# A change to a kernel

A Trainium2 kernel in Tile for eight cores. Each change is traced through the code before it is run; then its result is given, and at the end why.

## The inputs

From the reference program:

~~~python
D_MODEL = 2048
BATCH = 1
SEQ = 512
DEPTH = 1
NORM_EPS = 1e-6
N_BRANCH = 4
BRANCH_WIDTH = D_MODEL // 2
NUM_BUCKETS = 32
MAX_DISTANCE = 128
A_QK_DIM = 64
A_V_DIM = 2 * A_QK_DIM
A_HEADS = BRANCH_WIDTH // A_V_DIM
A_WIDTH = A_HEADS * A_V_DIM
Q_BLOCK = 128
B_HEAD_DIM = 64
B_HEADS = BRANCH_WIDTH // B_HEAD_DIM
B_KV_HEADS = B_HEADS // 4
B_WIDTH = B_HEADS * B_HEAD_DIM
WINDOW = 128
C_HEAD_DIM = 64
C_HEADS = BRANCH_WIDTH // C_HEAD_DIM
C_WIDTH = C_HEADS * C_HEAD_DIM
C_GROUPS = 2
C_STATE = 128
C_CONV = 4
CHUNK = 128
C_CONV_CH = C_WIDTH + 2 * C_GROUPS * C_STATE
D_WIDTH = BRANCH_WIDTH
D_CONV = 31
IN_SPLITS = (
    2 * A_HEADS * A_QK_DIM, 2 * A_HEADS * A_QK_DIM, A_WIDTH, A_WIDTH,
    B_WIDTH, B_KV_HEADS * B_HEAD_DIM, B_KV_HEADS * B_HEAD_DIM, B_WIDTH,
    C_CONV_CH, C_HEADS, C_WIDTH,
    2 * D_WIDTH, D_WIDTH,
    N_BRANCH * D_MODEL,
)
N_IN = sum(IN_SPLITS)
kernel_name = "hybrid_diffattn_swa_ssd_conformer"
_first_inputs = setup_float32
~~~

The reference program's inputs, by name, type and shape, before any split over the cores:

~~~text
x: bfloat16 [1, 512, 2048]
norm_w: bfloat16 [1, 2048]
w_in: bfloat16 [1, 2048, 20496]
diff_lambda: bfloat16 [1, 4, 64]
diff_subln_w: bfloat16 [1, 128]
swa_sinks: bfloat16 [1, 16]
ssd_conv_w: bfloat16 [1, 4, 1536]
ssd_conv_b: bfloat16 [1, 1536]
ssd_dt_bias: bfloat16 [1, 16]
ssd_a_log: bfloat16 [1, 16]
ssd_d: bfloat16 [1, 16]
ssd_norm_w: bfloat16 [1, 1024]
conf_conv_w: bfloat16 [1, 31, 1024]
conf_conv_b: bfloat16 [1, 1024]
conf_ln_w: bfloat16 [1, 1024]
conf_ln_b: bfloat16 [1, 1024]
w_branch: bfloat16 [1, 4, 1024, 2048]
w_out: bfloat16 [1, 2048, 2048]
rel_bias: bfloat16 [32, 24]
final_norm_w: bfloat16 [2048]
~~~

## The kernel

This version passes the check below.

~~~python
import math
import ml_dtypes
import numpy as np
import concourse.bass as bass
from concourse import mybir
BF = mybir.dt.bfloat16
F32 = mybir.dt.float32
F16 = mybir.dt.float16
E = mybir.EngineType
ACT = mybir.ActivationFunctionType
OP = mybir.AluOpType
AX = mybir.AxisListType
NEG = -1.0e30
GROUPS = [list(range(8))]
ALL8 = ("core_a", "core_b", "hbm")
O_AQ, O_AK, O_AV, O_AG = 0, 1024, 2048, 3072
O_BQ, O_BK, O_BV, O_BG = 4096, 5120, 5376, 5632
O_CX, O_CB, O_CC, O_DT, O_CZ = 6656, 7680, 7936, 8192, 8208
O_DV, O_DGT, O_DG, O_MG = 9232, 10256, 11280, 12304
def input_shard_spec():
    return {
        "w_branch": (None, None, None, ALL8),
        "conf_conv_w": (None, None, ALL8),
        "conf_conv_b": (None, ALL8),
        "conf_ln_w": (None, ALL8),
        "conf_ln_b": (None, ALL8),
        "ssd_norm_w": (None, ALL8),
        "swa_sinks": (None, ALL8),
        "ssd_dt_bias": (None, ALL8),
        "ssd_a_log": (None, ALL8),
        "ssd_d": (None, ALL8),
    }
def _bucket(d):
    n = np.maximum(d, 0)
    nf = np.maximum(n, 1).astype(np.float32)
    large = 16 + (np.log(nf / np.float32(16)) / np.float32(math.log(8.0)) * np.float32(16)).astype(np.int32)
    large = np.minimum(large, 31)
    return np.where(n < 16, n, large)
def _onehot(dist, valid):
    m = np.zeros((33, dist.shape[0]), np.float32)
    b = _bucket(dist)
    for v in range(dist.shape[0]):
        m[b[v] if valid[v] else 32, v] = 1.0
    return m
def kernel(tc, ins, outs):
    nc = tc.nc
    bf = ml_dtypes.bfloat16
    ar = np.arange(128)
    eye = np.eye(128, dtype=np.float32)
    dA = 511 - np.arange(640)
    dB = 255 - np.arange(384)
    cb_np = np.concatenate([eye, eye[::-1], np.where(ar[None, :] < ar[:, None], NEG, 0.0), np.ones((128, 128))], axis=1)
    c_bf = nc.inline_tensor(cb_np.astype(bf), name="c_bf")
    c2_np = np.zeros((128, 1280), np.float32)
    c2_np[0:33, 0:1024] = np.concatenate([_onehot(dA, dA >= 0), _onehot(dB, (dB >= 0) & (dB < 128))], axis=1)
    c2_np[:, 1024:1152] = ar[:, None] <= ar[None, :]
    c2_np[:, 1152:1280] = ar[:, None] % 64 == ar[None, :] % 64
    c_2 = nc.inline_tensor(c2_np.astype(bf), name="c_2")
    selg = np.zeros((2, 8), np.float32)
    selg[0, :4] = 1.0
    selg[1, 4:] = 1.0
    c_sel = nc.inline_tensor(selg, name="c_sel")
    x, w_in = ins["x"], ins["w_in"]
    out = outs[0]
    pid = nc.sync.partition_id()
    gid = nc.gpsimd.partition_id()
    stt = nc.vector.scalar_tensor_tensor
    mm = nc.tensor.matmul
    from contextlib import ExitStack
    with ExitStack() as es:
        cst = es.enter_context(tc.sbuf_pool(name="cst", bufs=1))
        wp = es.enter_context(tc.sbuf_pool(name="wp", bufs=9))
        sb = es.enter_context(tc.sbuf_pool(name="sb", bufs=1))
        sb2 = es.enter_context(tc.sbuf_pool(name="sb2", bufs=2))
        pj = es.enter_context(tc.psum_pool(name="pj", bufs=2))
        pa = es.enter_context(tc.psum_pool(name="pa", bufs=1))
        px = es.enter_context(tc.psum_pool(name="px", bufs=4))
        dr = es.enter_context(tc.tile_pool(name="dr", bufs=1, space=bass.MemoryType.DRAM))
        xts = [sb.tile([128, 2048], BF, name="xt", tag="x4", bufs=4) for _ in range(4)]
        xv = x[0].rearrange("(t p) d -> p t d", p=128)
        for t in range(4):
            nc.sync.dma_start(out=xts[t][:], in_=xv[:, t, :])
        cbf = cst.tile([128, 512], BF, name="cbf")
        nc.scalar.dma_start(out=cbf[:], in_=c_bf[:, :])
        ident, jrev, mneg, ones_bf = cbf[:, 0:128], cbf[:, 128:256], cbf[:, 256:384], cbf[:, 384:512]
        nwr = cst.tile([16, 128], BF, name="nwr")
        nc.scalar.dma_start(out=nwr[:], in_=ins["norm_w"][0].rearrange("(k p) -> k p", p=128))
        wv = w_in[0].rearrange("(k p) n -> p k n", p=128)
        prow = cst.tile([46, 128], BF, name="prow")
        nc.gpsimd.memset(prow[:], 0.0)
        small = [(prow[0:31, :], ins["conf_conv_w"][0])]
        for off, r, n in ((pid * 64 + 1024, 1, 64), (pid * 128, 0, 128)):
            small.append((prow[34 + 4 * r:38 + 4 * r, 0:n], ins["ssd_conv_w"][0][:, bass.ds(off, n)]))
            small.append((prow[42 + r:43 + r, 0:n], ins["ssd_conv_b"][:, bass.ds(off, n)]))
        for r, nm in ((31, "conf_conv_b"), (32, "conf_ln_w"), (33, "conf_ln_b"), (44, "diff_subln_w"), (45, "ssd_norm_w")):
            small.append((prow[r:r + 1, :], ins[nm][:, :]))
        hs = cst.tile([128, 4, 2], BF, name="hs")
        for j, nm in ((1, "ssd_dt_bias"), (2, "ssd_a_log"), (0, "swa_sinks"), (3, "ssd_d")):
            small.append((hs[:, j, :], ins[nm][:, :].partition_broadcast(128)))
        tab = cst.tile([33, 3], BF, name="tab")
        small.append((tab[0:32, 0:1], ins["rel_bias"][:, bass.ds(pid, 1)]))
        small.append((tab[0:32, 1:3], ins["rel_bias"][:, bass.ds(pid * 2 + 8, 2)]))
        c2 = cst.tile([128, 1280], BF, name="c2")
        small.append((c2[:], c_2[:, :]))
        lamr = cst.tile([128, 4, 64], BF, name="lamr")
        small.append((lamr[:], ins["diff_lambda"][0].partition_broadcast(128)))
        sel = cst.tile([128, 8], F32, name="sel")
        small.append((sel[:], c_sel[bass.ds(pid // 4, 1), :].partition_broadcast(128)))
        def load(o, i, n=8):
            step = o.shape[1] // n
            for h in range(n):
                nc.sync.dma_start(out=o[:, step * h:step * h + step], in_=i[:, step * h:step * h + step])
                if small:
                    a, b = small.pop(0)
                    nc.sync.dma_start(out=a, in_=b)
        def load_w(col):
            w = wp.tile([128, 16, 128], BF, name="w", tag="w")
            load(w, wv[:, :, bass.ds(col, 128)])
            return w
        def load_mg(b):
            w = wp.tile([128, 16, 256], BF, name="wq", tag="wq", bufs=2)
            load(w, wv[:, :, bass.ds(pid * 256 + (O_MG + b * 2048), 256)])
            return w
        wMG = [load_mg(0)]
        wCM = wp.tile([128, 16, 128], BF, name="w", tag="w")
        load(wCM[:, :, 0:64], wv[:, :, bass.ds(pid * 64 + O_CB, 64)], 4)
        load(wCM[:, :, 64:128], wv[:, :, bass.ds(pid * 64 + O_BK, 64)], 4)
        wCX = load_w(pid * 128 + O_CX)
        wDV, wDG = load_w(pid * 128 + O_DV), load_w(pid * 128 + O_DGT)
        wtm = wp.tile([128, 16, 130], BF, name="wtm", bufs=1)
        nc.sync.dma_start(out=wtm[:, :, 0:2], in_=wv[:, :, bass.ds(pid * 2 + O_DT, 2)])
        load(wtm[:, :, 2:130], wv[:, :, bass.ds(pid * 128 + O_AV, 128)])
        wAQ, wAK, wAG = load_w(pid * 128 + O_AQ), load_w(pid * 128 + O_AK), load_w(pid * 128 + O_AG)
        wCZ = load_w(pid * 128 + O_CZ)
        wMG.append(load_mg(1))
        wBQ, wBG = load_w(pid * 128 + O_BQ), load_w(pid * 128 + O_BG)
        wMG.append(load_mg(2))
        wDg = load_w(pid * 128 + O_DG)
        wMG.append(load_mg(3))
        wb = []
        for b in range(4):
            w = wp.tile([128, 8, 256], BF, name="wb", tag="w")
            load(w, ins["w_branch"][0, b].rearrange("(k p) d -> p k d", p=128), 4)
            wb.append(w)
        wo = {}
        wov = ins["w_out"][0]
        nhalf = cst.tile([128, 1], F32, name="nhalf")
        nc.gpsimd.memset(nhalf[:], -0.5)
        one = cst.tile([128, 1], F32, name="one")
        nc.gpsimd.memset(one[:], 1.0)
        nw = cst.tile([128, 16], F32, name="nw")
        hT = cst.tile([128, 16, 512], BF, name="hT", tag="hT")
        gts = [cst.tile([128, 4, 512], F16, name="gts%d" % d) for d in range(2)]
        pg = [pj.tile([128, 512], F32, name="ps", tag="ps") for _ in range(2)]
        SP = 1600
        sst = [cst.tile([128, 4], F32, name="ss%d" % t) for t in range(4)]
        xns = []
        def sums(t):
            ss = sst[t]
            scr = sb2.tile([128, SP], BF, name="scr", bufs=1)
            scv = sb2.tile([128, 2048 - SP], BF, name="scv", bufs=1)
            nc.scalar.activation(scr[:], xts[t][:, 0:SP], ACT.Square, accum_out=ss[:, 0:1])
            stt(scv[:], xts[t][:, SP:2048], 1.0, xts[t][:, SP:2048], OP.mult, OP.mult, accum_out=ss[:, 1:2])
            stt(ss[:, 2:3], ss[:, 0:1], 2048e-6, ss[:, 1:2], OP.add, OP.add)
            nc.gpsimd.tensor_tensor(ss[:, 3:4], ss[:, 2:3], nhalf[:], OP.pow)
        def norm(t):
            xn = sb2.tile([128, 2048], BF, name="xn", tag="xn")
            nc.vector.tensor_scalar(xn[:], xts[t][:], sst[t][:, 3:4], math.sqrt(2048.0), OP.mult, OP.mult)
            xns.append(xn)
        def flip(t):
            ts = slice(t * 128, t * 128 + 128)
            for k0, n in ((0, 8), (8, 4), (12, 4)):
                pt = px.tile([128, 8, 128], BF, name="pt", tag="x")
                for k in range(n):
                    nc.tensor.transpose(pt[:, k, :], xns[t][:, (k0 + k) * 128:(k0 + k) * 128 + 128], ident)
                if k0 == 8:
                    for k in range(n):
                        nc.scalar.activation(hT[:, k0 + k, ts], pt[:, k, :], ACT.Copy, scale=nw[:, k0 + k:k0 + k + 1])
                else:
                    nc.vector.tensor_tensor(hT[:, k0:k0 + n, ts], pt[:, 0:n, :], nw[:, k0:k0 + n].unsqueeze(2).to_broadcast([128, n, 128]), OP.mult)
        def mg0(t):
            for d in range(2):
                for k in range(16):
                    mm(pg[d][:, t * 128:t * 128 + 128], lhsT=wMG[0][:, k, d * 128:d * 128 + 128], rhs=hT[:, k, t * 128:t * 128 + 128],
                       start=(k == 0), stop=(k == 15))
        with tc.manual_schedule(engines={E.PE, E.DVE, E.Activation, E.Pool}):
            warm = cst.tile([128, 512], BF, name="warm", tag="yall0")
            nc.vector.memset(warm[:], 0.0)
            pw = px.tile([128, 512], F32, name="pw", tag="x")
            for _ in range(11):
                mm(pw[:], lhsT=warm[:, 0:128], rhs=warm[:], start=True, stop=True)
            sums(0)
            pn = px.tile([128, 16], BF, name="pn", tag="x")
            nc.tensor.transpose(pn[:], nwr[:], ident[0:16, 0:16])
            nc.vector.tensor_copy(nw[:], pn[:])
            norm(0)
            sums(1)
            norm(1)
            flip(0)
            sums(2)
            flip(1)
            norm(2)
            sums(3)
            flip(2)
            norm(3)
            mg0(0)
            flip(3)
            mg0(1)
            mg0(2)
            mg0(3)
        for d in range(2):
            nc.scalar.activation(gts[d][:, 0, :], pg[d][:], ACT.Tanh, scale=0.5)
        ohc = c2[0:33, 0:1024]
        nc.gpsimd.memset(tab[32:33, :], NEG)
        utri = cst.tile([128, 128], F32, name="utri")
        p2 = cst.tile([128, 128], F32, name="p2")
        ones_f = cst.tile([128, 128], F32, name="ones_f")
        nc.gpsimd.memset(ones_f[:], 1.0)
        pp = px.tile([128, 46], BF, name="pp", tag="x")
        nc.tensor.transpose(pp[:], prow[:], ident[0:46, 0:46])
        par = cst.tile([128, 46], F32, name="par")
        nc.vector.tensor_copy(par[:], pp[:])
        parh = cst.tile([128, 46], F32, name="parh")
        nc.vector.tensor_scalar(parh[:], par[:], 0.5, None, OP.mult)
        wA = cst.tile([128, 1], F32, name="wA")
        nc.vector.tensor_scalar(wA[:], par[:, 44:45], 0.5 * 0.8, None, OP.mult)
        hsf = cst.tile([128, 4, 2], F32, name="hsf")
        nsink = cst.tile([128, 2], F32, name="nsink")
        dskf = cst.tile([128, 1], F32, name="dskf")
        aneg = cst.tile([128, 2], F32, name="aneg")
        nlam = cst.tile([128, 1], F32, name="nlam")
        TA = cst.tile([128, 512], BF, name="TA")
        TB = cst.tile([128, 2, 256], BF, name="TB")
        def small2():
            nc.vector.tensor_copy(hsf[:], hs[:])
            nc.vector.tensor_scalar(nsink[:], hsf[:, 0, :], -1.0, None, OP.mult)
            for h in range(2):
                nc.vector.tensor_copy(dskf[64 * h:64 * h + 64, :], hsf[64 * h:64 * h + 64, 3, h:h + 1])
            nc.vector.tensor_copy(utri[:], c2[:, 1024:1152])
            nc.vector.tensor_copy(p2[:], c2[:, 1152:1280])
            nc.scalar.activation(aneg[:], hsf[:, 2, :], ACT.Exp)
            lp = cst.tile([128, 2, 64], F32, name="lp")
            lv = lamr[:].rearrange("p (a b) d -> p a b d", b=2)
            nc.vector.tensor_tensor(lp[:], lv[:, :, 0, :], lv[:, :, 1, :], OP.mult)
            ls = cst.tile([128, 2], F32, name="ls")
            nc.vector.tensor_reduce(ls[:], lp[:], axis=AX.X, op=OP.add)
            le = cst.tile([128, 2], F32, name="le")
            nc.scalar.activation(le[:], ls[:], ACT.Exp)
            stt(nlam[:], le[:, 1:2], -0.2, le[:, 0:1], OP.add, OP.subtract)
            gv = dr.tile([3, 1024], BF, name="gv")
            gsb = sb2.tile([3, 1024], BF, name="gsb", tag="xn")
            for j in range(2):
                pb = px.tile([3, 512], F32, name="pb", tag="x")
                mm(pb[:], lhsT=tab[:], rhs=ohc[:, j * 512:j * 512 + 512], start=True, stop=True)
                nc.scalar.copy(gsb[:, j * 512:j * 512 + 512], pb[:])
            nc.gpsimd.dma_start(out=gv[:], in_=gsb[:])
            def overlap(row, col, n):
                a = gv[row:row + 1, col:col + n]
                return bass.AP(a.tensor, a.offset, [[1, 128], [1, n]])
            nc.gpsimd.dma_start(out=TA[:], in_=overlap(0, 0, 512))
            for h in range(2):
                nc.gpsimd.dma_start(out=TB[:, h, :], in_=overlap(1 + h, 640, 256))
        done = set()
        bg = []
        def drain(n):
            for _ in range(min(n, len(bg))):
                bg.pop(0)()
        def ptile(name, w, evac):
            ps = pj.tile([128, 512], F32, name="ps", tag="ps")
            for k in range(16):
                mm(ps[:], lhsT=w[:, k, :], rhs=hT[:, k, :], start=(k == 0), stop=(k == 15))
                if k in (3, 7, 11):
                    drain(1)
                    yield
            evac(ps)
            done.add(name)
            drain(1)
            yield
        def run(g):
            for _ in g:
                pass
        def silu2(dst):
            def f(ps):
                t = sb2.tile([128, 512], F16, name="th", tag="th")
                nc.scalar.activation(t[:], ps[:], ACT.Tanh, scale=0.5)
                stt(dst[:], t[:], 1.0, ps[:], OP.add, OP.mult)
            return f
        def conv4(ps, P, wc, bcol, dst):
            pd = sb2.tile([128, 515], BF, name="pd", tag="pd")
            nc.gpsimd.memset(pd[:, 0:3], 0.0)
            nc.scalar.copy(pd[0:P, 3:515], ps[0:P, :])
            u = [sb2.tile([128, 512], F32, name="cu%d" % i, tag="f2", bufs=6) for i in range(2)]
            nc.vector.tensor_scalar(u[0][0:P], pd[0:P, 0:512], parh[0:P, wc:wc + 1], parh[0:P, bcol:bcol + 1], OP.mult, OP.add)
            for q in range(1, 4):
                stt(u[q % 2][0:P], pd[0:P, q:q + 512], parh[0:P, wc + q:wc + q + 1], u[(q + 1) % 2][0:P], OP.mult, OP.add)
            t = sb2.tile([128, 512], F16, name="th", tag="th")
            nc.scalar.activation(t[0:P], u[1][0:P], ACT.Tanh)
            stt(dst[0:P, :], t[0:P], 1.0, u[1][0:P], OP.add, OP.mult)
        cml = sb.tile([128, 512], BF, name="cml")
        cg = cst.tile([128, 8, 512], BF, name="cg", tag="yall3")
        bckv = sb.tile([128, 4, 512], BF, name="bckv", tag="x4", bufs=4)
        cBC, kvT = bckv[:, 0:2, :], bckv[:, 2:4, :]
        def allgather(dst, src):
            with tc.collective(replica_groups=GROUPS, shared_outs=[dst], sems=1) as cc:
                inc = cc.remote_dma_broadcast_einops(dst, src, remote_sem=cc.sems[0], repeat="R p f -> S p R f")
                cc.wait_inc(cc.sems[0], inc, acquire=[dst])
        def evCM(ps):
            nc.scalar.copy(cml[64:128, :], ps[64:128, :])
            conv4(ps, 64, 38, 43, cml)
            allgather(cg[:], cml[:])
            cgv = cg[:].rearrange("p (j r) f -> p j r f", j=2)
            for s in range(2):
                nc.gpsimd.dma_start(out=cBC[64 * s:64 * s + 64, :, :], in_=cgv[0:64, :, bass.ds(gid // 4 * 2 + s, 1), :].rearrange("p j r f -> p j (r f)"))
                nc.gpsimd.dma_start(out=kvT[64 * s:64 * s + 64, :, :], in_=cgv[64:128, :, bass.ds(gid // 2, 1), :].rearrange("p j r f -> p j (r f)"))
        cx = sb.tile([128, 512], BF, name="cx")
        run(ptile("CM", wCM, evCM))
        run(ptile("CX", wCX, lambda ps: conv4(ps, 128, 34, 42, cx)))
        dv = sb.tile([128, 512], BF, name="dv")
        hp = sb.tile([128, 30 + 512], BF, name="hp")
        dac2 = sb.tile([128, 2, 512], F32, name="dacc", tag="x4", bufs=4)
        dacc = [dac2[:, i, :] for i in range(2)]
        dc = dacc[0]
        def evDG(ps):
            tg = sb2.tile([128, 512], F16, name="th", tag="th")
            nc.scalar.activation(tg[:], ps[:], ACT.Tanh, scale=0.5)
            nc.gpsimd.memset(hp[:, 0:30], 0.0)
            stt(hp[:, 30:542], tg[:], 1.0, dv[:], OP.add, OP.mult)
            bg.append(lambda: nc.vector.tensor_scalar(dacc[0], hp[:, 0:512], parh[:, 0:1], par[:, 31:32], OP.mult, OP.add))
            for j in range(1, 31):
                bg.append(lambda j=j: stt(dacc[j % 2], hp[:, j:j + 512], parh[:, j:j + 1], dacc[(j + 1) % 2], OP.mult, OP.add))
        run(ptile("DV", wDV, lambda ps: nc.scalar.copy(dv[:], ps[:])))
        run(ptile("DG", wDG, evDG))
        small2()
        vA = sb.tile([128, 4, 128], BF, name="vA")
        vB = sb.tile([128, 4, 64], BF, name="vB")
        dtr = sb.tile([128, 4, 2], F32, name="dtr")
        for t in range(4):
            ps = pj.tile([128, 512], F32, name="ps", tag="ps")
            for k in range(16):
                mm(ps[:, 0:130], lhsT=hT[:, k, t * 128:t * 128 + 128], rhs=wtm[:, k, :], start=(k == 0), stop=(k == 15))
            nc.vector.tensor_tensor(dtr[:, t, :], ps[:, 0:2], hsf[:, 1, :], OP.add)
            nc.scalar.copy(vA[:, t, :], ps[:, 2:130])
            drain(2)
        dta = sb.tile([128, 4, 2], F32, name="dta")
        nc.vector.tensor_scalar(dta[:], dtr[:], -1.0, None, OP.mult)
        nc.vector.tensor_tensor(dta[:], dta[:], dtr[:], OP.min)
        nc.scalar.activation(dta[:], dta[:], ACT.Exp)
        nc.scalar.activation(dta[:], dta[:], ACT.Ln, bias=one[:, 0:1])
        dtt = sb.tile([128, 4, 2], F32, name="dtt")
        stt(dtt[:], dtr[:], 0.0, dta[:], OP.max, OP.add)
        da = sb.tile([128, 4, 2], F32, name="da")
        stt(da[:], dtt[:], -1.0, aneg[:].unsqueeze(1).to_broadcast([128, 4, 2]), OP.mult, OP.mult)
        s2z = sb.tile([128, 512], BF, name="s2z")
        s2a = sb.tile([128, 512], BF, name="s2a")
        s2b = sb.tile([128, 512], BF, name="s2b")
        s2d = sb.tile([128, 512], BF, name="s2d")
        yall = [cst.tile([128, 8, 512], BF, name="yall%d" % b) for b in range(3)]
        stat = sb.tile([128, 3, 4], F32, name="stat")
        statr = sb.tile([128, 8, 12], F32, name="statr")
        def colsum(js):
            p = px.tile([128, 3, 4], F32, name="cs", tag="x")
            for j, src in js:
                for t in range(4):
                    mm(p[:, j, t:t + 1], lhsT=src[:, t * 128:t * 128 + 128], rhs=ones_bf[:, 0:1], start=True, stop=True)
            lo, hi = js[0][0], js[-1][0] + 1
            nc.vector.tensor_copy(stat[:, lo:hi, :], p[:, lo:hi, :])
        ygs = sb.tile([128, 1024], F32, name="ygs", tag="x4", bufs=4)
        yg, sts = ygs[:, 0:512], ygs[:, 512:896].rearrange("p (c n) -> p c n", c=3)
        cB, cC = cBC[:, 0, :], cBC[:, 1, :]
        def mixC():
            pc = px.tile([128, 2, 8], F32, name="pc", tag="x")
            dav = da[:].rearrange("p c h -> p (c h)")
            mm(pc[:, 0, :], lhsT=utri, rhs=dav, start=True, stop=True)
            mm(pc[:, 1, :], lhsT=ones_f, rhs=dav, start=True, stop=True)
            acum = sb.tile([128, 4, 2], F32, name="acum")
            nc.vector.tensor_copy(acum[:].rearrange("p c h -> p (c h)"), pc[:, 0, :])
            dst = sb.tile([128, 4, 2], F32, name="dst")
            nc.vector.tensor_tensor(dst[:].rearrange("p c h -> p (c h)"), pc[:, 1, :], acum[:].rearrange("p c h -> p (c h)"), OP.subtract)
            nc.scalar.activation(dst[:], dst[:], ACT.Exp)
            px1 = px.tile([128, 4, 128], BF, name="px1", tag="x")
            for c in range(4):
                nc.tensor.transpose(px1[:, c, :], cx[:, c * 128:c * 128 + 128], ident)
            xdt = sb.tile([128, 4, 2, 64], BF, name="xdt")
            nc.vector.tensor_tensor(xdt[:].rearrange("p c h q -> p (c h) q"), px1[:].rearrange("p c (h q) -> p (c h) q", h=2),
                                    dtt[:].rearrange("p c h -> p (c h)").unsqueeze(2).to_broadcast([128, 8, 64]), OP.mult)
            xds = sb.tile([128, 4, 2, 64], BF, name="xds")
            nc.vector.tensor_tensor(xds[:].rearrange("p c h q -> p (c h) q"), xdt[:].rearrange("p c h q -> p (c h) q"),
                                    dst[:].rearrange("p c h -> p (c h)").unsqueeze(2).to_broadcast([128, 8, 64]), OP.mult)
            yield
            ea, mt, cme = [], [], []
            ea2 = sb.tile([128, 2, 512], F32, name="ea2", tag="x4", bufs=4)
            decs = []
            for h in range(2):
                pbc = px.tile([128, 4, 128], F32, name="pbc", tag="x")
                for c in range(4):
                    mm(pbc[:, c, :], lhsT=da[:, c, h:h + 1].to_broadcast([128, 128]), rhs=utri, start=True, stop=True)
                e = ea2[:, h, :]
                nc.scalar.activation(e, pbc[:].rearrange("p c l -> p (c l)"), ACT.Exp)
                ea.append(e)
                arg = sb2.tile([128, 4, 128], F32, name="arg", tag="f2", bufs=6)
                nc.vector.tensor_tensor(arg[:], pbc[:], acum[:, :, h:h + 1].to_broadcast([128, 4, 128]), OP.subtract)
                nc.gpsimd.tensor_tensor(arg[:], arg[:], mneg.unsqueeze(1).to_broadcast([128, 4, 128]), OP.add)
                dec = sb2.tile([128, 512], F32, name="dec", tag="f2", bufs=6)
                nc.scalar.activation(dec[:], arg[:].rearrange("p c l -> p (c l)"), ACT.Exp)
                decs.append(dec)
                yield
            pbt = px.tile([128, 4, 128], BF, name="pbt", tag="x")
            for c in range(3):
                nc.tensor.transpose(pbt[:, c, :], cB[:, c * 128:c * 128 + 128], ident)
            bT = sb.tile([128, 3, 128], BF, name="bT")
            nc.scalar.copy(bT[:], pbt[:, 0:3, :])
            pcb = px.tile([128, 512], F32, name="pcb", tag="x")
            for c in range(4):
                mm(pcb[:, c * 128:c * 128 + 128], lhsT=cB[:, c * 128:c * 128 + 128], rhs=cC[:, c * 128:c * 128 + 128], start=True, stop=True)
            for h in range(2):
                m = sb.tile([128, 512], BF, name="mt%d" % h)
                nc.vector.tensor_tensor(m[:], decs[h][:], pcb[:], OP.mult)
                mt.append(m)
                ce = sb.tile([128, 512], BF, name="cme%d" % h)
                nc.gpsimd.tensor_tensor(ce[:], ea[h], cC, OP.mult)
                cme.append(ce)
            yield
            pst = px.tile([128, 3, 128], F32, name="pst", tag="x")
            for c in range(3):
                mm(pst[:, c, :], lhsT=bT[:, c, :], rhs=xds[:, c].rearrange("p h q -> p (h q)"), start=True, stop=True)
            nc.scalar.copy(sts, pst[:])
            prev = sb.tile([128, 2, 128], F32, name="prev")
            prevb = sb.tile([128, 3, 128], BF, name="prevb")
            nc.scalar.copy(prevb[:, 0, :], sts[:, 0, :])
            for c in (1, 2):
                for h in range(2):
                    src = sts[:, 0, 64 * h:64 * h + 64] if c == 1 else prev[:, 0, 64 * h:64 * h + 64]
                    stt(prev[:, c - 1, 64 * h:64 * h + 64], src, ea[h][:, c * 128 + 127:c * 128 + 128], sts[:, c, 64 * h:64 * h + 64], OP.mult, OP.add)
                nc.scalar.copy(prevb[:, c, :], prev[:, c - 1, :])
            while "CZ" not in done:
                yield
            yield
            py = px.tile([128, 512], F32, name="py", tag="x")
            for c in range(4):
                for h in range(2):
                    o = py[64 * h:64 * h + 64, c * 128:c * 128 + 128]
                    mm(o, lhsT=xdt[:, c, h, :], rhs=mt[h][:, c * 128:c * 128 + 128], start=True, stop=(c == 0))
                    if c:
                        mm(o, lhsT=prevb[:, c - 1, 64 * h:64 * h + 64], rhs=cme[h][:, c * 128:c * 128 + 128], start=False, stop=True)
            yc0 = sb2.tile([128, 512], F32, name="yc0", tag="f2", bufs=6)
            stt(yc0[:], cx[:], dskf[:, 0:1], py[:], OP.mult, OP.add)
            stt(yg, yc0[:], 0.5, s2z[:], OP.mult, OP.mult)
            sq = sb2.tile([128, 512], BF, name="sq", tag="pd")
            nc.scalar.activation(sq[:], yg, ACT.Square)
            yield
            colsum([(0, sq)])
            while bg:
                yield
            dcb = sb.tile([128, 512], BF, name="dcb", tag="xds")
            nc.scalar.copy(dcb[:], dc)
            dsq = sb2.tile([128, 512], BF, name="sq", tag="pd")
            nc.scalar.activation(dsq[:], dc, ACT.Square)
            yield
            colsum([(1, dcb), (2, dsq)])
            with tc.collective(replica_groups=GROUPS, shared_outs=[statr[:]], sems=1) as cc:
                inc = cc.remote_dma_broadcast_einops(statr[:], stat[:].rearrange("p a f -> p (a f)"), remote_sem=cc.sems[0], repeat="R p f -> S p R f")
                cc.wait_inc(cc.sems[0], inc, acquire=[statr[:]])
            while "Dg" not in done:
                yield
            rsum = sb.tile([128, 3, 4], F32, name="rsum")
            tmpc = sb.tile([128, 8, 4], F32, name="tmpc")
            nc.vector.tensor_tensor(tmpc[:], statr[:, :, 0:4], sel[:].unsqueeze(2).to_broadcast([128, 8, 4]), OP.mult)
            nc.vector.tensor_reduce(rsum[:, 0, :], tmpc[:].rearrange("p r c -> p c r"), axis=AX.X, op=OP.add)
            nc.vector.tensor_reduce(rsum[:, 1:3, :].rearrange("p a c -> p (a c)"), statr[:, :, 4:12].rearrange("p r c -> p c r"), axis=AX.X, op=OP.add)
            mv = sb.tile([128, 4, 4], F32, name="mv")
            nc.vector.tensor_scalar(mv[:, 0, :], rsum[:, 0, :], 1.0 / 512, 1e-6, OP.mult, OP.add)
            nc.vector.tensor_scalar(mv[:, 2, :], rsum[:, 1, :], 1.0 / 1024, None, OP.mult)
            stt(mv[:, 3, :], mv[:, 2, :], -1.0, mv[:, 2, :], OP.mult, OP.mult)
            stt(mv[:, 1, :], rsum[:, 2, :], 1.0 / 1024, mv[:, 3, :], OP.mult, OP.add)
            nc.vector.tensor_scalar(mv[:, 1, :], mv[:, 1, :], 0.0, 1e-6, OP.max, OP.add)
            rv = sb.tile([128, 3, 4], F32, name="rv")
            nc.gpsimd.tensor_tensor(rv[:, 0:2, :], mv[:, 0:2, :], nhalf[:].unsqueeze(2).to_broadcast([128, 2, 4]), OP.pow)
            nc.vector.tensor_tensor(rv[:, 2, :], mv[:, 2, :], rv[:, 1, :], OP.mult)
            rvh = sb.tile([128, 2, 3, 4], BF, name="rvh")
            nc.vector.tensor_copy(rvh[:, 0], rv[:])
            nc.vector.tensor_tensor(rvh[:, 1], rv[:], rvh[:, 0], OP.subtract)
            yield
            def rowb(j):
                p = px.tile([128, 512], F32, name="gs", tag="x")
                for t in range(4):
                    for i in range(2):
                        mm(p[:, t * 128:t * 128 + 128], lhsT=rvh[:, i, j, t:t + 1].to_broadcast([128, 128]), rhs=ident, start=(i == 0), stop=(i == 1))
                return p
            pC = rowb(0)
            yc = sb2.tile([128, 512], BF, name="yc", tag="pd")
            stt(yc[:], yg, par[:, 45:46], pC[:], OP.mult, OP.mult)
            allgather(yall[2][:], yc[:])
            pD, pM = rowb(1), rowb(2)
            xd = sb2.tile([128, 512], F32, name="xd", tag="f2", bufs=6)
            nc.vector.tensor_tensor(xd[:], dc, pD[:], OP.mult)
            nc.vector.tensor_tensor(xd[:], xd[:], pM[:], OP.subtract)
            nc.vector.tensor_scalar(xd[:], xd[:], parh[:, 32:33], parh[:, 33:34], OP.mult, OP.add)
            td = sb2.tile([128, 512], F16, name="th", tag="th")
            nc.scalar.activation(td[:], xd[:], ACT.Tanh)
            sd = sb2.tile([128, 512], F32, name="sd", tag="f2", bufs=6)
            stt(sd[:], td[:], 1.0, xd[:], OP.add, OP.mult)
            yd = sb2.tile([128, 512], BF, name="yd", tag="pd")
            stt(yd[:], sd[:], 0.5, s2d[:], OP.mult, OP.mult)
            y3 = cst.tile([128, 8, 512], BF, name="y3", tag="yall3")
            yall.append(y3)
            allgather(y3[:], yd[:])
        qT = sb.tile([128, 512], BF, name="qT", tag="q")
        kT = sb.tile([128, 512], BF, name="kT", tag="k")
        ya = sb.tile([128, 512], BF, name="ya", tag="dv")
        def mixA():
            while not {"AQ", "AK"} <= done:
                yield
            for i in (3, 2, 1, 0):
                n = 128 * (i + 1)
                qs = slice(128 * i, 128 * i + 128)
                ps = pa.tile([128, 2, 512], F32, name="sc", tag="sc")
                for m in range(2):
                    mm(ps[:, m, 0:n], lhsT=qT[64 * m:64 * m + 64, qs], rhs=kT[64 * m:64 * m + 64, 0:n], start=True, stop=False)
                for m in range(2):
                    mm(ps[:, m, 0:n], lhsT=jrev, rhs=TA[:, 384 - 128 * i:512], start=False, stop=True)
                ngm = sb2.tile([128, 2], F32, name="ngm")
                nc.vector.tensor_reduce(ngm[:], ps[:, :, 0:n], axis=AX.X, op=OP.max, negate=True)
                P = sb2.tile([128, 2, 512], BF, name="P", tag="xn")
                sm = sb2.tile([128, 2], F32, name="sm")
                for m in range(2):
                    nc.scalar.activation(P[:, m, 0:n], ps[:, m, 0:n], ACT.Exp, bias=ngm[:, m:m + 1], accum_out=sm[:, m:m + 1])
                yield
                rr = sb2.tile([128, 2], F32, name="rr")
                nc.vector.reciprocal(rr[:], sm[:])
                nc.vector.tensor_tensor(rr[:, 1:2], rr[:, 1:2], nlam[:], OP.mult)
                a0 = sb2.tile([128, 512], BF, name="a0")
                nc.vector.tensor_scalar(a0[:, 0:n], P[:, 0, 0:n], rr[:, 0:1], None, OP.mult)
                aa = sb2.tile([128, 512], BF, name="aa")
                stt(aa[:, 0:n], P[:, 1, 0:n], rr[:, 1:2], a0[:, 0:n], OP.mult, OP.add)
                yield
                pat = px.tile([128, 4, 128], BF, name="pat", tag="x")
                for kt in range(i + 1):
                    nc.tensor.transpose(pat[:, kt, :], aa[:, kt * 128:kt * 128 + 128], ident)
                aT = sb2.tile([128, 4, 128], BF, name="aT", tag="aT")
                nc.scalar.copy(aT[:, 0:i + 1, :], pat[:, 0:i + 1, :])
                yield
                po = px.tile([128, 128], F32, name="po", tag="x")
                for kt in range(i + 1):
                    mm(po[:], lhsT=aT[:, kt, :], rhs=vA[:, kt, :], start=(kt == 0), stop=(kt == i))
                so = sb2.tile([128, 128], F32, name="so")
                s1 = sb2.tile([128, 2], F32, name="s1")
                nc.scalar.activation(so[:], po[:], ACT.Square, accum_out=s1[:, 0:1])
                nc.vector.tensor_scalar(s1[:, 1:2], s1[:, 0:1], 1.0 / 128, 1e-6, OP.mult, OP.add)
                rs = sb2.tile([128, 1], F32, name="rs")
                nc.gpsimd.tensor_tensor(rs[:], s1[:, 1:2], nhalf[:, 0:1], OP.pow)
                yo = sb2.tile([128, 128], BF, name="yo")
                nc.vector.tensor_scalar(yo[:], po[:], rs[:, 0:1], None, OP.mult)
                yield
                while "AG" not in done:
                    yield
                pyt = px.tile([128, 128], BF, name="pyt", tag="x")
                nc.tensor.transpose(pyt[:], yo[:], ident)
                stt(ya[:, qs], pyt[:], wA[:, 0:1], s2a[:, qs], OP.mult, OP.mult)
            allgather(yall[0][:], ya[:])
            done.add("A")
        qB = sb.tile([128, 512], BF, name="qB")
        yb = sb.tile([128, 512], BF, name="yb", tag="cml")
        kB = kvT[:, 0, :]
        def mixB():
            while "BQ" not in done:
                yield
            pv = px.tile([128, 4, 64], BF, name="pv", tag="x")
            for t in range(4):
                nc.tensor.transpose(pv[:, t, :], kvT[0:64, 1, t * 128:t * 128 + 128], ident[0:64, 0:64])
            nc.scalar.copy(vB[:], pv[:])
            for i in range(4):
                qs = slice(128 * i, 128 * i + 128)
                lo = max(0, i - 1) * 128
                n = 128 * (i + 1) - lo
                nb = n // 128
                ps = pa.tile([128, 2, 512], F32, name="scb", tag="sc")
                for h in range(2):
                    mm(ps[:, h, 0:n], lhsT=qB[64 * h:64 * h + 64, qs], rhs=kB[64 * h:64 * h + 64, lo:lo + n], start=True, stop=False)
                for h in range(2):
                    mm(ps[:, h, 0:n], lhsT=jrev, rhs=TB[:, h, 256 - n:256], start=False, stop=True)
                ngm = sb2.tile([128, 2], F32, name="ngmb")
                nc.vector.tensor_reduce(ngm[:], ps[:, :, 0:n], axis=AX.X, op=OP.max, negate=True)
                nc.vector.tensor_tensor(ngm[:], ngm[:], nsink[:], OP.min)
                P = sb2.tile([128, 2, 256], BF, name="PB", tag="PB")
                sm = sb2.tile([128, 2], F32, name="smb")
                for h in range(2):
                    nc.scalar.activation(P[:, h, 0:n], ps[:, h, 0:n], ACT.Exp, bias=ngm[:, h:h + 1], accum_out=sm[:, h:h + 1])
                sk = sb2.tile([128, 2], F32, name="sk")
                nc.vector.tensor_tensor(sk[:], ngm[:], nsink[:], OP.subtract)
                nc.scalar.activation(sk[:], sk[:], ACT.Exp)
                yield
                nc.vector.tensor_tensor(sm[:], sm[:], sk[:], OP.add)
                rr = sb2.tile([128, 2], F32, name="rrb")
                nc.vector.reciprocal(rr[:], sm[:])
                for h in range(2):
                    nc.vector.tensor_scalar(P[:, h, 0:n], P[:, h, 0:n], rr[:, h:h + 1], None, OP.mult)
                yield
                pbt2 = px.tile([128, 4, 128], BF, name="pbt2", tag="x")
                for h in range(2):
                    for kt in range(nb):
                        nc.tensor.transpose(pbt2[:, h * nb + kt, :], P[:, h, kt * 128:kt * 128 + 128], ident)
                pT = sb2.tile([128, 4, 128], BF, name="pT", tag="pT")
                nc.scalar.copy(pT[:, 0:2 * nb, :], pbt2[:, 0:2 * nb, :])
                yield
                while "BG" not in done:
                    yield
                pyb = px.tile([128, 128], F32, name="pyb", tag="x")
                for h in range(2):
                    for kt in range(nb):
                        mm(pyb[64 * h:64 * h + 64, :], lhsT=vB[:, lo // 128 + kt, :], rhs=pT[:, h * nb + kt, :], start=(kt == 0), stop=(kt == nb - 1))
                stt(yb[:, qs], pyb[:], 0.5, s2b[:, qs], OP.mult, OP.mult)
            allgather(yall[1][:], yb[:])
            done.add("B")
        def mg(b, d):
            return ptile("MG%d%d" % (b, d), wMG[b][:, :, d * 128:d * 128 + 128],
                         lambda ps: nc.scalar.activation(gts[d][:, b, :], ps[:], ACT.Tanh, scale=0.5))
        fill = [
            ptile("AQ", wAQ, lambda ps: nc.scalar.mul(qT[:], ps[:], 0.125)),
            ptile("AK", wAK, lambda ps: nc.scalar.copy(kT[:], ps[:])),
            ptile("CZ", wCZ, silu2(s2z)),
            ptile("AG", wAG, silu2(s2a)),
            ptile("BQ", wBQ, lambda ps: nc.scalar.mul(qB[:], ps[:], 0.125)),
            ptile("BG", wBG, silu2(s2b)),
            mg(1, 0), mg(1, 1),
            ptile("Dg", wDg, silu2(s2d)),
            mg(2, 0), mg(2, 1), mg(3, 0), mg(3, 1),
        ]
        mix = [mixC(), mixA(), mixB()]
        i = 0
        while fill or mix:
            for g in list(mix):
                try:
                    next(g)
                except StopIteration:
                    mix.remove(g)
            while fill:
                try:
                    next(fill[0])
                    break
                except StopIteration:
                    fill.pop(0)
            if not fill:
                drain(4)
        def load_wo(ks, pool, tag, **kw):
            w = pool.tile([128, len(ks), 2048], BF, name="wo", tag=tag, **kw)
            for j, k in enumerate(ks):
                r0 = (k % 8) * 256 + (k // 8) * 128
                load(w[:, j, :], wov[r0:r0 + 128, :], 4)
                wo[k] = w[:, j, :]
        for k in range(5):
            load_wo([k], wp, "w")
        for k in (5, 7):
            load_wo([k, k + 1], wp, "wq", bufs=2)
        fnw = sb2.tile([128, 1024], BF, name="fnw", tag="f2", bufs=6)
        xres = sb2.tile([128, 1024], BF, name="xres", tag="f2", bufs=6)
        for h in range(2):
            nc.sync.dma_start(out=fnw[64 * h:64 * h + 64, :], in_=ins["final_norm_w"][h * 1024:h * 1024 + 1024].unsqueeze(0).partition_broadcast(64))
            nc.sync.dma_start(out=xres[64 * h:64 * h + 64, :], in_=x[0][bass.ds(pid * 64, 64), h * 1024:h * 1024 + 1024])
        mr = [sb.tile([128, 8, 64], BF, name="mr%d" % d, tag="mt%d" % d) for d in range(2)]
        acc = [sb2.tile([128, 512], F32, name="uacc%d" % d, tag="f2", bufs=6) for d in range(2)]
        mgd = [sb.tile([128, 512], BF, name="mg%d" % d, tag="cme%d" % d) for d in range(2)]
        for b in range(4):
            for d in range(2):
                ps = pj.tile([128, 512], F32, name="ps", tag="ps")
                for k in range(8):
                    mm(ps[:], lhsT=wb[b][:, k, d * 128:d * 128 + 128], rhs=yall[b][:, k, :], start=(k == 0), stop=(k == 7))
                if b == 0:
                    stt(acc[d][:], gts[d][:, b, :], 1.0, ps[:], OP.add, OP.mult)
                else:
                    u = sb2.tile([128, 512], F32, name="u", tag="f2", bufs=6)
                    stt(u[:], gts[d][:, b, :], 1.0, ps[:], OP.add, OP.mult)
                    nc.vector.tensor_tensor((mgd[d] if b == 3 else acc[d])[:], acc[d][:], u[:], OP.add)
                if d == 1 and b < 2:
                    load_wo([9 + 2 * b, 10 + 2 * b], cst, "yall%d" % b)
                    load_wo([13 + b], wp, "w")
                if d == 1 and b == 2:
                    load_wo([15], cst, "yall2")
                if b == 3:
                    with tc.collective(replica_groups=GROUPS, shared_outs=[mr[d][:]], sems=1) as cc:
                        inc = cc.remote_dma_broadcast_einops(mr[d][:], mgd[d][:].rearrange("p (s f) -> p s f", s=8), remote_sem=cc.sems[0], rearrange="R p S f -> S p R f")
                        cc.wait_inc(cc.sems[0], inc, acquire=[mr[d][:]])
        po2 = pa.tile([128, 2, 512], F32, name="po2", tag="sc")
        def oproj(k, j):
            for h in range(2):
                mm(po2[64 * h:64 * h + 64, j, :], lhsT=mr[k // 8][:, k % 8, :], rhs=wo[k][:, h * 1024 + j * 512:h * 1024 + j * 512 + 512],
                   start=(k == 0), stop=(k == 15))
        for j in range(2):
            for k in range(8):
                oproj(k, j)
        for j in range(2):
            for k in range(8, 16):
                oproj(k, j)
        res = sb.tile([128, 1024], F32, name="res", tag="x4", bufs=4)
        sr = sb.tile([128, 2], F32, name="sr")
        rsq = sb2.tile([128, 1024], BF, name="rsq", tag="xn")
        rfw = sb.tile([128, 1024], F32, name="rfw", tag="x4", bufs=4)
        for j in range(2):
            js = slice(j * 512, j * 512 + 512)
            stt(res[:, js], po2[:, j, :], 0.5, xres[:, js], OP.mult, OP.add)
            nc.scalar.activation(rsq[:, js], res[:, js], ACT.Square, accum_out=sr[:, j:j + 1])
            nc.vector.tensor_tensor(rfw[:, js], res[:, js], fnw[:, js], OP.mult)
        pf = px.tile([128, 2], F32, name="pf", tag="x")
        mm(pf[:], lhsT=p2, rhs=sr[:], start=True, stop=True)
        sf = sb.tile([128, 2], F32, name="sf")
        nc.vector.tensor_reduce(sf[:, 0:1], pf[:], axis=AX.X, op=OP.add)
        nc.vector.tensor_scalar(sf[:, 0:1], sf[:, 0:1], 1.0 / 2048, 1e-6, OP.mult, OP.add)
        nc.gpsimd.tensor_tensor(sf[:, 1:2], sf[:, 0:1], nhalf[:, 0:1], OP.pow)
        fin = sb2.tile([128, 1024], BF, name="fin", tag="f2", bufs=6)
        nc.vector.tensor_scalar(fin[:], rfw[:], sf[:, 1:2], None, OP.mult)
        fall = cst.tile([128, 8, 1024], BF, name="fall", tag="hT")
        allgather(fall[:], fin[:])
        ov = out[0].rearrange("(r t) (h f) -> h t r f", t=64, h=2)
        for h in range(2):
            (nc.sync if h == 0 else nc.scalar).dma_start(out=ov[h], in_=fall[64 * h:64 * h + 64, :, :])
~~~

## The check

Each version is built for the chip and then run in the instruction-level simulator with its race detector on. The run must end, and the outputs must be finite and agree with the reference within bounds. A version can fail by a data race, a semaphore race, a deadlock, NaN or inf, wrong values, a read of memory that it has not written, or a refusal by the build. The simulator fills memory that was never written with NaN and refuses most reads of bytes that still belong to an earlier tile. Tile gives a tile its slot at its first write; tiles of one tag take their slots in the order in which the code first writes them, while other ready work may be reordered; a deadlock over slots is found when the kernel is built.

## Change 1, to the kernel above

~~~diff
--- before.py
+++ after.py
@@ -3,6 +3,8 @@
 import numpy as np
 import concourse.bass as bass
 from concourse import mybir
+from concourse.libnrt import ArmIdentity
+from concourse.replica_groups import dma_engine_bitmask_d2d, get_dma_mask_from_physical
 BF = mybir.dt.bfloat16
 F32 = mybir.dt.float32
 F16 = mybir.dt.float16
@@ -115,16 +117,16 @@
                     nc.sync.dma_start(out=a, in_=b)
         def load_w(col):
             w = wp.tile([128, 16, 128], BF, name="w", tag="w")
-            load(w, wv[:, :, bass.ds(col, 128)])
+            load(w, wv[:, :, bass.ds(col, 128)], 4 if small else 8)
             return w
         def load_mg(b):
             w = wp.tile([128, 16, 256], BF, name="wq", tag="wq", bufs=2)
-            load(w, wv[:, :, bass.ds(pid * 256 + (O_MG + b * 2048), 256)])
+            load(w, wv[:, :, bass.ds(pid * 256 + (O_MG + b * 2048), 256)], 4 if b == 0 else 8)
             return w
         wMG = [load_mg(0)]
         wCM = wp.tile([128, 16, 128], BF, name="w", tag="w")
-        load(wCM[:, :, 0:64], wv[:, :, bass.ds(pid * 64 + O_CB, 64)], 4)
-        load(wCM[:, :, 64:128], wv[:, :, bass.ds(pid * 64 + O_BK, 64)], 4)
+        load(wCM[:, :, 0:64], wv[:, :, bass.ds(pid * 64 + O_CB, 64)], 2)
+        load(wCM[:, :, 64:128], wv[:, :, bass.ds(pid * 64 + O_BK, 64)], 2)
         wCX = load_w(pid * 128 + O_CX)
         wDV, wDG = load_w(pid * 128 + O_DV), load_w(pid * 128 + O_DGT)
         wtm = wp.tile([128, 16, 130], BF, name="wtm", bufs=1)
@@ -152,24 +154,27 @@
         hT = cst.tile([128, 16, 512], BF, name="hT", tag="hT")
         gts = [cst.tile([128, 4, 512], F16, name="gts%d" % d) for d in range(2)]
         pg = [pj.tile([128, 512], F32, name="ps", tag="ps") for _ in range(2)]
-        SP = 1600
+        SP = 1792
         sst = [cst.tile([128, 4], F32, name="ss%d" % t) for t in range(4)]
         xns = []
         def sums(t):
-            ss = sst[t]
             scr = sb2.tile([128, SP], BF, name="scr", bufs=1)
             scv = sb2.tile([128, 2048 - SP], BF, name="scv", bufs=1)
-            nc.scalar.activation(scr[:], xts[t][:, 0:SP], ACT.Square, accum_out=ss[:, 0:1])
-            stt(scv[:], xts[t][:, SP:2048], 1.0, xts[t][:, SP:2048], OP.mult, OP.mult, accum_out=ss[:, 1:2])
+            nc.scalar.activation(scr[:], xts[t][:, 0:SP], ACT.Square, accum_out=sst[t][:, 0:1])
+            stt(scv[:], xts[t][:, SP:2048], 1.0, xts[t][:, SP:2048], OP.mult, OP.mult, accum_out=sst[t][:, 1:2])
+        def rstd(t):
+            ss = sst[t]
             stt(ss[:, 2:3], ss[:, 0:1], 2048e-6, ss[:, 1:2], OP.add, OP.add)
             nc.gpsimd.tensor_tensor(ss[:, 3:4], ss[:, 2:3], nhalf[:], OP.pow)
         def norm(t):
             xn = sb2.tile([128, 2048], BF, name="xn", tag="xn")
             nc.vector.tensor_scalar(xn[:], xts[t][:], sst[t][:, 3:4], math.sqrt(2048.0), OP.mult, OP.mult)
             xns.append(xn)
-        def flip(t):
+        def flip(t, mid=lambda: None):
             ts = slice(t * 128, t * 128 + 128)
             for k0, n in ((0, 8), (8, 4), (12, 4)):
+                if k0 == 8:
+                    mid()
                 pt = px.tile([128, 8, 128], BF, name="pt", tag="x")
                 for k in range(n):
                     nc.tensor.transpose(pt[:, k, :], xns[t][:, (k0 + k) * 128:(k0 + k) * 128 + 128], ident)
@@ -187,22 +192,27 @@
             warm = cst.tile([128, 512], BF, name="warm", tag="yall0")
             nc.vector.memset(warm[:], 0.0)
             pw = px.tile([128, 512], F32, name="pw", tag="x")
-            for _ in range(11):
-                mm(pw[:], lhsT=warm[:, 0:128], rhs=warm[:], start=True, stop=True)
+            def keep_warm(n):
+                for _ in range(n):
+                    mm(pw[:], lhsT=warm[:, 0:128], rhs=warm[:], start=True, stop=True)
+            keep_warm(11)
             sums(0)
             pn = px.tile([128, 16], BF, name="pn", tag="x")
             nc.tensor.transpose(pn[:], nwr[:], ident[0:16, 0:16])
+            rstd(0)
             nc.vector.tensor_copy(nw[:], pn[:])
+            keep_warm(5)
+            sums(1)
             norm(0)
-            sums(1)
+            rstd(1)
+            sums(2)
             norm(1)
-            flip(0)
-            sums(2)
-            flip(1)
+            flip(0, lambda: rstd(2))
+            sums(3)
             norm(2)
-            sums(3)
+            flip(1, lambda: rstd(3))
+            norm(3)
             flip(2)
-            norm(3)
             mg0(0)
             flip(3)
             mg0(1)
@@ -679,36 +689,57 @@
                     with tc.collective(replica_groups=GROUPS, shared_outs=[mr[d][:]], sems=1) as cc:
                         inc = cc.remote_dma_broadcast_einops(mr[d][:], mgd[d][:].rearrange("p (s f) -> p s f", s=8), remote_sem=cc.sems[0], rearrange="R p S f -> S p R f")
                         cc.wait_inc(cc.sems[0], inc, acquire=[mr[d][:]])
-        po2 = pa.tile([128, 2, 512], F32, name="po2", tag="sc")
-        def oproj(k, j):
+        chunks = ((0, 512), (512, 256), (768, 256))
+        po2 = [px.tile([128, n], F32, name="po2", tag="x") for _, n in chunks]
+        def oproj(c, k):
+            c0, n = chunks[c]
             for h in range(2):
-                mm(po2[64 * h:64 * h + 64, j, :], lhsT=mr[k // 8][:, k % 8, :], rhs=wo[k][:, h * 1024 + j * 512:h * 1024 + j * 512 + 512],
+                mm(po2[c][64 * h:64 * h + 64, :], lhsT=mr[k // 8][:, k % 8, :], rhs=wo[k][:, h * 1024 + c0:h * 1024 + c0 + n],
                    start=(k == 0), stop=(k == 15))
-        for j in range(2):
-            for k in range(8):
-                oproj(k, j)
-        for j in range(2):
+        for k in range(8):
+            for c in range(3):
+                oproj(c, k)
+        sr = sb.tile([128, 3], F32, name="sr")
+        rfw = []
+        for c, (c0, n) in enumerate(chunks):
             for k in range(8, 16):
-                oproj(k, j)
-        res = sb.tile([128, 1024], F32, name="res", tag="x4", bufs=4)
-        sr = sb.tile([128, 2], F32, name="sr")
-        rsq = sb2.tile([128, 1024], BF, name="rsq", tag="xn")
-        rfw = sb.tile([128, 1024], F32, name="rfw", tag="x4", bufs=4)
-        for j in range(2):
-            js = slice(j * 512, j * 512 + 512)
-            stt(res[:, js], po2[:, j, :], 0.5, xres[:, js], OP.mult, OP.add)
-            nc.scalar.activation(rsq[:, js], res[:, js], ACT.Square, accum_out=sr[:, j:j + 1])
-            nc.vector.tensor_tensor(rfw[:, js], res[:, js], fnw[:, js], OP.mult)
-        pf = px.tile([128, 2], F32, name="pf", tag="x")
+                oproj(c, k)
+            cs = slice(c0, c0 + n)
+            res = sb2.tile([128, n], F32, name="res", tag="f2", bufs=6)
+            stt(res[:], po2[c][:], 0.5, xres[:, cs], OP.mult, OP.add)
+            rsq = sb2.tile([128, n], BF, name="rsq", tag="xn")
+            nc.scalar.activation(rsq[:], res[:], ACT.Square, accum_out=sr[:, c:c + 1])
+            if c < 2:
+                rf = sb.tile([128, 512], F32, name="rfw%d" % c, tag="x4", bufs=4)
+                rfw.append(rf)
+            nc.vector.tensor_tensor(rfw[min(c, 1)][:, c0 % 512:c0 % 512 + n], res[:], fnw[:, cs], OP.mult)
+        pf = px.tile([128, 3], F32, name="pf", tag="x")
         mm(pf[:], lhsT=p2, rhs=sr[:], start=True, stop=True)
         sf = sb.tile([128, 2], F32, name="sf")
         nc.vector.tensor_reduce(sf[:, 0:1], pf[:], axis=AX.X, op=OP.add)
         nc.vector.tensor_scalar(sf[:, 0:1], sf[:, 0:1], 1.0 / 2048, 1e-6, OP.mult, OP.add)
         nc.gpsimd.tensor_tensor(sf[:, 1:2], sf[:, 0:1], nhalf[:, 0:1], OP.pow)
-        fin = sb2.tile([128, 1024], BF, name="fin", tag="f2", bufs=6)
-        nc.vector.tensor_scalar(fin[:], rfw[:], sf[:, 1:2], None, OP.mult)
-        fall = cst.tile([128, 8, 1024], BF, name="fall", tag="hT")
-        allgather(fall[:], fin[:])
-        ov = out[0].rearrange("(r t) (h f) -> h t r f", t=64, h=2)
-        for h in range(2):
-            (nc.sync if h == 0 else nc.scalar).dma_start(out=ov[h], in_=fall[64 * h:64 * h + 64, :, :])
+        fins, falls = [], []
+        for j in range(2):
+            fin = sb2.tile([128, 512], BF, name="fin%d" % j, tag="aT")
+            nc.vector.tensor_scalar(fin[:], rfw[j][:], sf[:, 1:2], None, OP.mult)
+            fins.append(fin)
+            falls.append(cst.tile([128, 8, 512], BF, name="fall%d" % j, tag=("hT", "yall3")[j]))
+        place = {}
+        for k in range(128):
+            a = ArmIdentity(k, n=128)
+            place[a.logical] = a.pa
+        with tc.collective(replica_groups=GROUPS, shared_outs=[f[:] for f in falls], sems=2) as cc:
+            for arm in tc.SwitchCoreId([E.Pool], n=128):
+                me = arm.logical % 8
+                dst = place[arm.logical - me]
+                mask = get_dma_mask_from_physical(arm.pa.phys, dst.phys) & dma_engine_bitmask_d2d()
+                for j in range(2):
+                    cc.remote_dma(falls[j][:, me, :], fins[j][:], remote_sem=cc.sems[j], pid=dst.pnc, routing_id=dst.rid, dma_engine_mask=mask)
+                if me == 0:
+                    for j in range(2):
+                        cc.wait_inc(cc.sems[j], 8 * mask.bit_count(), acquire=[falls[j][:]])
+        ov = out[0].rearrange("(r t) (h j f) -> h j t r f", t=64, h=2, j=2)
+        for j in range(2):
+            for h in range(2):
+                (nc.sync if h == 0 else nc.scalar).dma_start(out=ov[h, j], in_=falls[j][64 * h:64 * h + 64, :, :])
~~~

### Trace

1. The diff in order.
 - Two imports: `ArmIdentity` and the DMA mask helpers.
 - `load_w`, `load_mg(0)` and the two `wCM` loads use fewer, larger pieces, which changes how often `small` is popped.
 - `SP` goes from 1600 to 1792. `sums` is split into `sums` and `rstd`. `flip` gains `mid`.
 - The manual schedule is reordered and `keep_warm(5)` is added on `pw`.
 - `po2` moves from tag `sc` to three tiles of tag `x`. `res` moves to tag `f2`, and `rfw` becomes two `x4` tiles. `sr` and `pf` get three columns.
 - `fin` becomes two tiles of tag `aT`. `fall` becomes two tiles of tags `hT` and `yall3`.
 - The last `allgather` is replaced by `remote_dma` calls to one core, with two semaphores and a wait in one arm. The output becomes four DMAs.

2. Are all small parameters still loaded? `small` holds 1 conv entry, 4 from the ssd loop, 5 rows, 4 `hs`, 2 `tab`, then `c2`, `lamr` and `sel`: 19. The pieces are 4 (`wMG[0]`), 2+2 (`wCM`), 4 (`wCX`), 4 (`wDV`) and, with 3 entries left, 4 (`wDG`): 20. The nineteenth piece pops the last entry. The steps 16//4 = 4 and 16//2 = 8 cover dim 1 exactly, so every byte is loaded.

3. Can the reordered manual schedule lock?
 - ACT runs squares 0, 1, 2, the `flip(0)` evacuation at k0=8, square 3, then the `flip(1)` evacuation.
 - DVE runs sums 0, `rstd(0)`, `nw`, sums 1, norm 0, `rstd(1)`, sums 2, norm 1, the first evacuation of flip 0, `rstd(2)`, its last evacuation, sums 3, norm 2.
 - `rstd(2)` waits for square 2, which stands ahead of every flip in ACT's order. Norm 2 needs slot 0 of `xn` (two slots). Its readers are the transposes of `flip(0)`, earlier on PE, and their evacuations are earlier on DVE and ACT.
 - Norm 3 takes slot 1 after `flip(1)`, and `rstd(3)` comes after square 3. `xns` is appended in the order 0, 1, 2, 3. No wait points backwards.

4. Does `pw` upset the four `x` slots? The order is `pw`, `pn`, then the `pt` tiles. The third `pt` needs a released slot. The last writer of `pw` is `keep_warm(5)`, ahead of `flip(0)` on PE, and `pn` is read by the `nw` copy before norm 0. The release is reached. `scr` plus `scv` is 3584+512 = 4096 bytes, the same as 3200+896.

5. Does the output projection accumulate correctly? The chunks are 512, 256 and 256 columns, one bank each, and `pf` takes the fourth `x` slot. For h=0 the output covers partitions 0-63, for h=1 partitions 64-127. By the Trainium skill's PSUM page, `first_mm` clears only the bank and the quadrants written, so the k=0 start of h=1 leaves h=0's bits alone. With k=0, 7, 8 and 15, `mr[0]`, `mr[0]`, `mr[1]` and `mr[1]` are read; the start is at 0 and the stop at 15. The columns h*1024+768 to h*1024+1023 close each half, so the sums are complete.

6. Do the tail's elementwise tiles fit? `f2` slots are 2 KiB; `fnw` and `xres` hold two of six, and the accumulators are free by then, leaving room for three `res`. `rfw[1]` gets columns 0:256 at c=1 and 256:512 at c=2, both before `fins[1]` reads it. `sr` columns 0, 1 and 2 are all written before `mm(pf...)`. Each `fin` is 1024 bytes, equal to an `aT` slot. Each `fall` is 8 KiB, inside the 16 KiB `hT` slot and equal to `yall3`. `y3`'s last readers are the b=3 matmuls, before `fin` can exist.

7. Do the output indices agree? `ov[h, j]` is [64, 8, 512], and so is `falls[j][64*h:64*h+64]`. Row r*64+t and column h*1024+j*512+f match `fin`'s partition 64h+t. The layout holds.

8. Does the receiver's wait match its increments? Arm 0 waits for `8 * mask.bit_count()` with its own mask, from itself to itself. Each sender uses its own mask to `dst`. The count is right if all eight masks have equal bit counts after `& dma_engine_bitmask_d2d()`. The helpers' bodies are not printed, so this stays undecided.

9. Who writes `falls` on each core? `dst = place[arm.logical - me]`: for logical 0, 3 and 7 this is logical 0 every time. All eight sends, `falls[j][:, me, :]`, land on core 0: slots 0 to 7 for j=0 and j=1. On core 0 all of `falls` is written and `wait_inc` covers it. On core 3, no core names it as destination; its `falls` gets zero bytes, and `if me == 0` gives it no wait.

10. Is `falls` nevertheless read on core 3? The output loop stands outside the switch: `dma_start(out=ov[h, j], in_=falls[j][64 * h:64 * h + 64, :, :])` runs on every core. There, `falls[0]` covers the slot last written as `hT`, and `falls[1]` the slot last written as `y3`. The old `allgather` repeated its source to all eight cores; that went with the removed lines. Could the declaration `shared_outs=[f[:] for f in falls]` close this? It gives Tile an ordering for the tiles but puts no byte into core 3's SBUF. The check refuses a read of bytes that still belong to an earlier tile, and the four output DMAs on cores 1 to 7 are such reads. If they were tolerated, the outputs of those cores would hold old activations, which matters only if they are compared.

11. Weighing: loads, schedule, PSUM and indices close. The mask count is open for want of its helpers. The read of `falls` on seven cores is present on every schedule and is met at the final DMA. The forecast is a refused read of another tile's bytes. The remaining chance of passing rests on the declared shared outputs counting as written and on only core 0's output being compared.

Verdict before the run: it reads memory that it has not written, or goes out of bounds (chance of passing: 42 in 100).

### Result

The version read memory that it had not written, or went out of bounds.

~~~text
concourse.bass_interp.WorkerFailure: Worker process crashed during simulation: 2 (exit code 1), 5 (exit code 1), 6 (exit code 1), 8 (exit code 1)
Worker 2 raised RuntimeError: Attempt to read data for sbuf tensor fall0_1930 (id: 255) accessed memory that's potentially conflicting with
- hT_309 (line 154, id: 41)
(The other workers' errors are in this exception's `raised`, and on stderr.)
~~~

## Trying a fix

Steps 9 and 10 found it: `fall0_1930` is `falls[0]`, whose slot still belongs to `hT_309`, allocated at line 154. Every core's `out` needs its own gathered copy; no printed line exempts cores 1 to 7, so the single destination goes and both half-width gathers stay.

~~~diff
--- before.py
+++ after.py
@@ -726,18 +726,6 @@
             fins.append(fin)
             falls.append(cst.tile([128, 8, 512], BF, name="fall%d" % j, tag=("hT", "yall3")[j]))
-        place = {}
-        for k in range(128):
-            a = ArmIdentity(k, n=128)
-            place[a.logical] = a.pa
-        with tc.collective(replica_groups=GROUPS, shared_outs=[f[:] for f in falls], sems=2) as cc:
-            for arm in tc.SwitchCoreId([E.Pool], n=128):
-                me = arm.logical % 8
-                dst = place[arm.logical - me]
-                mask = get_dma_mask_from_physical(arm.pa.phys, dst.phys) & dma_engine_bitmask_d2d()
-                for j in range(2):
-                    cc.remote_dma(falls[j][:, me, :], fins[j][:], remote_sem=cc.sems[j], pid=dst.pnc, routing_id=dst.rid, dma_engine_mask=mask)
-                if me == 0:
-                    for j in range(2):
-                        cc.wait_inc(cc.sems[j], 8 * mask.bit_count(), acquire=[falls[j][:]])
+        for j in range(2):
+            allgather(falls[j][:], fins[j][:])
         ov = out[0].rearrange("(r t) (h j f) -> h j t r f", t=64, h=2, j=2)
         for j in range(2):
~~~

Each core's `falls[j]` receives eight 512-column slots, and its output DMAs wait for that gather's count through `acquire=[dst]`. The shapes equal those of the `yall` gathers, and the `hT` and `yall3` slots have room. The mask count left open in step 8 disappears. One more collective than the starting kernel is a small risk, as is a wrong value in the reordered parts that the stopped run never compared. Passing is likely. Chance of passing: 92 in 100.

The patched version passed the check.

The run confirms that the refused read is gone and that the other hunks pass together, none proven alone; the patched version was not run on a chip. The patch cures the fault, since all eight cores now receive both halves. It gives up the sends to one core, their masks and the shared collective. "Every core's `out` needs its own gathered copy" claims too much: the compared cores are not printed. Limiting the output loop to the receiving core would also remove the refused read, but it gives a right result only if the other cores' `out` need not be written, which is not printed.

## Why change 1 failed

A declaration puts no bytes in a buffer: `shared_outs` and `wait_inc` order accesses, and here only a send aimed at a core fills its copy. The rule against reading an earlier tile's bytes is the check's own. Before the change, `allgather(fall[:], fin[:])` filled every core's copy and `acquire=[dst]` held the output DMAs until it had landed.

On a chip (not run) seven cores would copy stale activations to `out`. Whether that spoils the result depends on whether `out` is shared or compared per core, which is not printed.

The trace in hindsight. The forecast was right, and steps 9 and 10 decided it. One clause proves false: step 9 says that `if me == 0` gives core 3 no wait, but a read after the join waits for the largest count announced in any arm, and on core 3 the join itself makes up that count. Step 8's "Arm 0 waits" is loose in the same way, since the arm only announces the count and the later reads wait for it. Neither changes the forecast, because a padded count brings no data. The counts recompute: 19 entries against 4+4+4+4+4 = 20 pieces, 3584+512 = 4096 bytes, and 8 KiB per `fall` in the 16 KiB `hT` slot. Step 8 rested on helpers whose bodies are not printed; the patched version no longer uses the masks or that wait, so its pass leaves the mask count undecided. The failing run does settle step 10's question: `shared_outs` did not count as a write on the cores that received nothing.

To carry over. When an all-to-all gather is replaced by sends to one core, check on which cores the later reads of the destination still run, and either restrict them to the core that received the bytes or send the bytes to every core that reads.
